# Finer interleaving of the adaLN modulation matmuls with the WKV chunk products: schedule list and tensor-engine steps

A Trainium2 kernel in raw Bass, reviewed for correctness before it was run.

## The reference

~~~python
import jax
import jax.numpy as jnp
from jax import lax
import numpy as np
D_MODEL = 1024
BATCH = 1
SEQ = 256
DEPTH = 2
DEC_BATCH = 8
DEC_SEQ = 1
PAST_LEN = 2048
PAGE_SIZE = 128
HEAD_SIZE = 64
N_HEADS = D_MODEL // HEAD_SIZE
DECAY_LORA = 64
AAA_LORA = 64
GATE_LORA = 128
CONV_WIDTH = 31
D_FF = ((8 * D_MODEL // 3 + 127) // 128) * 128
N_EXPERTS = 8
TOP_K = 2
D_FF_EXPERT = D_FF // 2
N_RWKV = (DEPTH + 1) // 2
N_CONV = DEPTH // 2
RMS_EPS = 1e-6
LN_EPS = 1e-5
GN_EPS = 64e-5
kernel_name = "rwkv7_conformer_conv_hybrid_adaln_step"
def rms_norm(x, g):
    xf = x.astype(jnp.float32)
    y = xf * lax.rsqrt(jnp.mean(xf * xf, axis=-1, keepdims=True) + RMS_EPS)
    return (y * g.astype(jnp.float32)).astype(x.dtype)
def adaln(c, w, b, n):
    p = jax.nn.silu(c) @ w + b
    return jnp.split(p, n, axis=-1)
def modulate(h, shift, scale):
    return h * (1 + scale[:, None, :]) + shift[:, None, :]
def rwkv7_time_mix(h, shift_prev, s0, mu, w_r, w_k, w_v, w_o, w0, w1, w2, a0, a1, a2,
                   g1, g2, k_k, k_a, r_k, lnx_g, lnx_b):
    B, T, D = h.shape
    f32 = jnp.float32
    h_prev = jnp.concatenate([shift_prev[:, None, :].astype(h.dtype), h[:, :-1]], axis=1)
    xx = h_prev - h
    xr, xw, xk, xv, xa, xg = [h + xx * mu[i] for i in range(6)]
    r = xr @ w_r
    k = xk @ w_k
    v = xv @ w_v
    w_raw = (w0 + jnp.tanh(xw @ w1) @ w2).astype(f32)
    log_decay = -jnp.exp(-jax.nn.softplus(-w_raw) - 0.5)
    a = jax.nn.sigmoid((a0 + (xa @ a1) @ a2).astype(f32))
    g = jax.nn.sigmoid(xg @ g1) @ g2
    def heads(t):
        return t.astype(f32).reshape(B, T, N_HEADS, HEAD_SIZE)
    kk = heads(k * k_k)
    kk = kk / jnp.maximum(jnp.sqrt(jnp.sum(kk * kk, axis=-1, keepdims=True)), 1e-12)
    k_eff = k.astype(f32) * (1 + (a - 1) * k_a.astype(f32))
    rh, kh, vh, ah = heads(r), heads(k_eff), heads(v), heads(a)
    decay = jnp.exp(heads(log_decay))
    def tm(t):
        return jnp.swapaxes(t, 0, 1)
    def step(S, inp):
        r_t, w_t, k_t, v_t, a_t, b_t = inp
        sa = jnp.einsum('bhij,bhj->bhi', S, a_t)
        S = S * w_t[:, :, None, :] + sa[..., None] * b_t[:, :, None, :] + v_t[..., None] * k_t[:, :, None, :]
        y = jnp.einsum('bhij,bhj->bhi', S, r_t)
        return S, y
    s_final, ys = lax.scan(step, s0.astype(f32),
                           (tm(rh), tm(decay), tm(kh), tm(vh), tm(-kk), tm(kk * ah)))
    y = jnp.swapaxes(ys, 0, 1)
    mean = jnp.mean(y, axis=-1, keepdims=True)
    var = jnp.mean(jnp.square(y - mean), axis=-1, keepdims=True)
    yn = ((y - mean) * lax.rsqrt(var + GN_EPS)).reshape(B, T, D) * lnx_g.astype(f32) + lnx_b.astype(f32)
    bonus = (jnp.sum(rh * kh * r_k.astype(f32), axis=-1, keepdims=True) * vh).reshape(B, T, D)
    out = ((yn + bonus).astype(h.dtype) * g) @ w_o
    return out, h[:, -1], s_final.astype(h.dtype)
def conformer_conv(h, buf, pw1_w, pw1_b, dw_w, dw_b, ln_g, ln_b, pw2_w, pw2_b):
    D = h.shape[-1]
    u = h @ pw1_w + pw1_b
    u = u[..., :D] * jax.nn.sigmoid(u[..., D:])
    full = jnp.concatenate([buf.astype(u.dtype), u], axis=1)
    z = lax.conv_general_dilated(full, dw_w[:, None, :].astype(u.dtype), window_strides=(1,),
                                 padding='VALID', dimension_numbers=('NWC', 'WIO', 'NWC'),
                                 feature_group_count=D) + dw_b
    zf = z.astype(jnp.float32)
    mean = jnp.mean(zf, axis=-1, keepdims=True)
    var = jnp.mean(jnp.square(zf - mean), axis=-1, keepdims=True)
    zn = ((zf - mean) * lax.rsqrt(var + LN_EPS) * ln_g.astype(jnp.float32) + ln_b.astype(jnp.float32)).astype(h.dtype)
    out = jax.nn.silu(zn) @ pw2_w + pw2_b
    return out, full[:, -(CONV_WIDTH - 1):, :]
def swiglu(h, w1, w3, w2):
    return (jax.nn.silu(h @ w1) * (h @ w3)) @ w2
def moe_swiglu(h, router_w, router_b, w1, w3, w2):
    logits = (h @ router_w + router_b).astype(jnp.float32)
    top_v, top_i = lax.top_k(logits, TOP_K)
    gates = jax.nn.softmax(top_v, axis=-1)
    combine = jnp.sum(jax.nn.one_hot(top_i, N_EXPERTS, dtype=jnp.float32) * gates[..., None], axis=-2)
    y = jnp.zeros_like(h)
    for e in range(N_EXPERTS):
        y = y + combine[..., e:e + 1].astype(h.dtype) * swiglu(h, w1[e], w3[e], w2[e])
    return y
def run_trunk(x, c, wkv0, shift0, conv0, shared, rw, cv, ffn, moe, fin):
    ada_w, ada_b, norm_mix_g, norm_ffn_g = shared
    wkv_out, shift_out, conv_out = [], [], []
    for i in range(DEPTH):
        j = i // 2
        sh1, sc1, gt1, sh2, sc2, gt2 = adaln(c, ada_w[i], ada_b[i], 6)
        h = modulate(rms_norm(x, norm_mix_g[i]), sh1, sc1)
        if i % 2 == 0:
            o, last, s = rwkv7_time_mix(h, shift0[j], wkv0[j], *[p[j] for p in rw])
            shift_out.append(last)
            wkv_out.append(s)
        else:
            o, buf = conformer_conv(h, conv0[j], *[p[j] for p in cv])
            conv_out.append(buf)
        x = x + gt1[:, None, :] * o
        h = modulate(rms_norm(x, norm_ffn_g[i]), sh2, sc2)
        if i % 2 == 0:
            f = swiglu(h, *[p[j] for p in ffn])
        else:
            f = moe_swiglu(h, *[p[j] for p in moe])
        x = x + gt2[:, None, :] * f
    final_g, final_ada_w, final_ada_b = fin
    sh, sc = adaln(c, final_ada_w, final_ada_b, 2)
    y = modulate(rms_norm(x, final_g), sh, sc)
    return y, jnp.stack(wkv_out), jnp.stack(shift_out), jnp.stack(conv_out)
def setup_inputs(seed: int = 0) -> dict:
    key = jax.random.key(seed)
    keys = jax.random.split(key, 64)
    cnt = [0]
    def nxt():
        cnt[0] += 1
        return keys[cnt[0] - 1]
    def nrm(shape, scale):
        return jax.random.normal(nxt(), shape, jnp.float32) * scale
    def unif(shape, lo, hi):
        return jax.random.uniform(nxt(), shape, jnp.float32, lo, hi)
    D = D_MODEL
    dinv = D ** -0.5
    A, C = N_RWKV, N_CONV
    inp = {}
    inp['x_prompt'] = nrm((BATCH, SEQ, D), 1.0)
    inp['x_sample'] = nrm((DEC_BATCH, DEC_SEQ, D), 1.0)
    inp['state_wkv'] = nrm((A, DEC_BATCH, N_HEADS, HEAD_SIZE, HEAD_SIZE), 0.3)
    inp['state_shift'] = nrm((A, DEC_BATCH, D), 1.0)
    inp['state_conv'] = nrm((C, DEC_BATCH, CONV_WIDTH - 1, D), 0.5)
    inp['c_prompt'] = nrm((BATCH, D), 1.0)
    inp['c_sample'] = nrm((DEC_BATCH, D), 1.0)
    inp['ada_w'] = nrm((DEPTH, D, 6 * D), 0.5 * dinv)
    inp['ada_b'] = nrm((DEPTH, 6 * D), 0.02)
    inp['norm_mix_g'] = 1.0 + nrm((DEPTH, D), 0.05)
    inp['norm_ffn_g'] = 1.0 + nrm((DEPTH, D), 0.05)
    inp['rw_mu'] = unif((A, 6, D), 0.0, 1.0)
    inp['rw_wr'] = nrm((A, D, D), dinv)
    inp['rw_wk'] = nrm((A, D, D), dinv)
    inp['rw_wv'] = nrm((A, D, D), dinv)
    inp['rw_wo'] = nrm((A, D, D), dinv)
    inp['rw_w0'] = unif((A, D), -5.5, -0.5)
    inp['rw_w1'] = nrm((A, D, DECAY_LORA), dinv)
    inp['rw_w2'] = nrm((A, DECAY_LORA, D), 0.1)
    inp['rw_a0'] = nrm((A, D), 0.1)
    inp['rw_a1'] = nrm((A, D, AAA_LORA), dinv)
    inp['rw_a2'] = nrm((A, AAA_LORA, D), 0.5 * AAA_LORA ** -0.5)
    inp['rw_g1'] = nrm((A, D, GATE_LORA), dinv)
    inp['rw_g2'] = nrm((A, GATE_LORA, D), GATE_LORA ** -0.5)
    inp['rw_kk'] = 0.85 + nrm((A, D), 0.05)
    inp['rw_ka'] = 1.0 + nrm((A, D), 0.05)
    inp['rw_rk'] = nrm((A, N_HEADS, HEAD_SIZE), 0.1)
    inp['rw_lnx_g'] = 1.0 + nrm((A, D), 0.05)
    inp['rw_lnx_b'] = nrm((A, D), 0.01)
    inp['cv_pw1_w'] = nrm((C, D, 2 * D), dinv)
    inp['cv_pw1_b'] = nrm((C, 2 * D), 0.01)
    inp['cv_dw_w'] = nrm((C, CONV_WIDTH, D), CONV_WIDTH ** -0.5)
    inp['cv_dw_b'] = nrm((C, D), 0.01)
    inp['cv_ln_g'] = 1.0 + nrm((C, D), 0.05)
    inp['cv_ln_b'] = nrm((C, D), 0.01)
    inp['cv_pw2_w'] = nrm((C, D, D), dinv)
    inp['cv_pw2_b'] = nrm((C, D), 0.01)
    inp['ffn_w1'] = nrm((A, D, D_FF), dinv)
    inp['ffn_w3'] = nrm((A, D, D_FF), dinv)
    inp['ffn_w2'] = nrm((A, D_FF, D), D_FF ** -0.5)
    inp['moe_router_w'] = nrm((C, D, N_EXPERTS), dinv)
    inp['moe_router_b'] = nrm((C, N_EXPERTS), 0.01)
    inp['moe_w1'] = nrm((C, N_EXPERTS, D, D_FF_EXPERT), dinv)
    inp['moe_w3'] = nrm((C, N_EXPERTS, D, D_FF_EXPERT), dinv)
    inp['moe_w2'] = nrm((C, N_EXPERTS, D_FF_EXPERT, D), D_FF_EXPERT ** -0.5)
    inp['final_g'] = 1.0 + nrm((D,), 0.05)
    inp['final_ada_w'] = nrm((D, 2 * D), 0.5 * dinv)
    inp['final_ada_b'] = nrm((2 * D,), 0.02)
    return inp
def reference(x_prompt, x_sample, state_wkv, state_shift, state_conv, c_prompt, c_sample,
              ada_w, ada_b, norm_mix_g, norm_ffn_g,
              rw_mu, rw_wr, rw_wk, rw_wv, rw_wo, rw_w0, rw_w1, rw_w2, rw_a0, rw_a1, rw_a2,
              rw_g1, rw_g2, rw_kk, rw_ka, rw_rk, rw_lnx_g, rw_lnx_b,
              cv_pw1_w, cv_pw1_b, cv_dw_w, cv_dw_b, cv_ln_g, cv_ln_b, cv_pw2_w, cv_pw2_b,
              ffn_w1, ffn_w3, ffn_w2,
              moe_router_w, moe_router_b, moe_w1, moe_w3, moe_w2,
              final_g, final_ada_w, final_ada_b):
    shared = (ada_w, ada_b, norm_mix_g, norm_ffn_g)
    rw = (rw_mu, rw_wr, rw_wk, rw_wv, rw_wo, rw_w0, rw_w1, rw_w2, rw_a0, rw_a1, rw_a2,
          rw_g1, rw_g2, rw_kk, rw_ka, rw_rk, rw_lnx_g, rw_lnx_b)
    cv = (cv_pw1_w, cv_pw1_b, cv_dw_w, cv_dw_b, cv_ln_g, cv_ln_b, cv_pw2_w, cv_pw2_b)
    ffn = (ffn_w1, ffn_w3, ffn_w2)
    moe = (moe_router_w, moe_router_b, moe_w1, moe_w3, moe_w2)
    fin = (final_g, final_ada_w, final_ada_b)
    b = x_prompt.shape[0]
    dt = x_prompt.dtype
    zero_wkv = jnp.zeros((N_RWKV, b, N_HEADS, HEAD_SIZE, HEAD_SIZE), dt)
    zero_shift = jnp.zeros((N_RWKV, b, D_MODEL), dt)
    zero_conv = jnp.zeros((N_CONV, b, CONV_WIDTH - 1, D_MODEL), dt)
    y_prompt, wkv_prompt, shift_prompt, conv_prompt = run_trunk(
        x_prompt, c_prompt, zero_wkv, zero_shift, zero_conv, shared, rw, cv, ffn, moe, fin)
    y_sample, wkv_sample, shift_sample, conv_sample = run_trunk(
        x_sample, c_sample, state_wkv, state_shift, state_conv, shared, rw, cv, ffn, moe, fin)
    return (y_prompt, y_sample, wkv_prompt, shift_prompt, conv_prompt, wkv_sample, shift_sample, conv_sample)
_drawn_inputs = setup_inputs
def setup_inputs(seed=0):
    import zlib
    import numpy as np
    out = dict(_drawn_inputs(seed))
    spreads = {}
    factors = {'rw_lnx_g': 5.383,
     'rw_lnx_b': 23.898,
     'cv_pw1_b': 5.704,
     'cv_dw_b': 8.0,
     'cv_ln_g': 3.858,
     'cv_ln_b': 36.889,
     'cv_pw2_b': 26.127,
     'moe_router_b': 14.717,
     'norm_ffn_g': 2.705}
    for name, (base, spread) in spreads.items():
        noise = np.random.default_rng([zlib.crc32(name.encode()), seed]).standard_normal(out[name].shape)
        drawn = base * np.exp(spread * noise) if base else spread * noise
        out[name] = jnp.asarray(drawn.astype(out[name].dtype))
    for name, factor in factors.items():
        out[name] = (out[name] * factor).astype(out[name].dtype)
    return out
~~~

## The kernel before

This version passed the check below.

Parts that the change does not touch are left out, as marked.

~~~python
from contextlib import ExitStack
import concourse.bass as bass
from concourse import mybir
F32 = mybir.dt.float32
I32 = mybir.dt.int32
ALU = mybir.AluOpType
ACT = mybir.ActivationFunctionType
AX = mybir.AxisListType.X
D = 1024
NB = D // 128
SEQ = 256
NS = 8
T = SEQ + NS
NC = 1 + NS
C = 64
NCH = SEQ // C
CW = 31
TAPS = 18
NG = 1
NV = 6
NF = 22
NE = 8
FE = 11
CAP = 96
NJ = NE + (2 * T) // CAP
BIG = 4096.0
RMS_EPS, LN_EPS, GN_EPS = 1e-6, 1e-5, 64e-5
DECAY = -0.6065306597126334
# ... lines 29 to 34 left out
NPAR = _n
SLOT = 2048
MSLOT = 3 * D
def plan_stream():
    plan = []
    for n, key in enumerate([("ada", n) for n in range(12)] + [("rkv", n) for n in range(12)]
                            + [("ada", n) for n in range(12, 56)] + [("g2", 0)] + [("wo", n) for n in range(4)]):
        plan.append((key, D if key[0] == "g2" else SLOT, n % 4))
    first = len(plan)
    order = list(range(4, 12)) + list(range(4))
    then = [("up", n) for n in range(NF)] + [("down", n) for n in range(2 * NB)]
    for n, key in enumerate(then):
        plan.append((key, FE * 128 if key[0] == "down" else SLOT, order[n % 12]))
    late = [s for s in (order[(len(then) + n) % 12] for n in range(12)) if s < 8]
    plan += [(("pw1", n), SLOT, late[n]) for n in range(8)]
    plan += [(("pw2", n), SLOT, 8 + n) for n in range(4)]
    return plan, first
def build(nc, io):
    ctx = ExitStack()
    with ctx:
        arena = ctx.enter_context(nc.sbuf_tensor("arena", [128, 53100], F32))
# ... lines 56 to 75 left out
        par = keep(NPAR)
        mod = keep(112, NC)
        ident = keep(128)
        ones = keep(128)
# ... lines 80 to 89 left out
        rtmp = keep(T)
        gain = keep(NB, NC)
        smt = keep(2, NB, NS)
        eps = keep(4)
        csil = keep(NB, NC)
        tg = keep(T)
        arow = keep(2, 512)
# ... lines 97 to 100 left out
        eidx = keep(16)
        shb = keep(NB, NC)
        shf = keep(NB, NS)
        rwt = keep(NB, NE)
# ... lines 105 to 127 left out
        sq1, sq2, sq3 = (at(sp0 + 384 + 1024 + 512 * n, NS, C) for n in range(3))
        ecl = at(sp0 + 384 + 2560, NB, NCH)
        assert sp0 + 384 + 2560 + 32 <= 53100
        yy = h[:, :, 1:T + 1]
# ... lines 132 to 149 left out
        NDG = (NF * T - 2 * T) // 128
# ... lines 151 to 177 left out
        jobf = at(mt0 + 556, 8)
        mx = at(mt0 + 564, 6)
        silm = at(mt0 + 644, 2, CAP)
        assert mt0 + 644 + 192 <= 53100, mt0 + 964
        jobi = ctx.enter_context(nc.sbuf_tensor("jobi", [1, 8], I32))
        bank = [ctx.enter_context(nc.psum_tensor(f"bank{n}", [128, 512], F32)) for n in range(8)]
        SEMS = """consts masks c_in csil par_in x_in lora_in shift_in conv_in router_in
            ada_mm ada_row ada_tr ada_ev square norm_sum norm_root norm_rstd gain hmul hadd hsamp hscaled
            xx xi kk_sq kk_root rk_prod p1_ready expc zeros
            e_P e_PT e_M32 e_M64 e_U1 e_NT e_QBT e_QKT e_U2 e_U3 e_T4 e_U4 e_T5 e_U5 e_U6
            e_P2 e_P2T e_P4 e_P4T e_P8 e_Btm e_Ktm e_Vtm e_W e_W2 e_X e_SA e_Y e_S0
            s_in s_out s_terms s_read s_fold s_sq3
            heads_ready gn_square gn_sum gn_root gn_rstd gn_mid gn_out ff_up ff_sil ff_h x_new glu_gate glu_mm conv_done tap tap_g tapped_g diag conv_mm conv_ev
            ln_mean ln_centered ln_square ln_root ln_scaled z_ready
            logits tokmajor tok_ev ranks_in ranked sel selg gath xe_ev w13 sil hev job y_ev sel_t selt_ev scat scat_ev
            curr curg x_job diff ediff joblist y_out shift_o wkv_o conv_o shb_ready
            table dve_chain pool_chain act_chain""".split()
        sems = {name: ctx.enter_context(nc.semaphore(name)) for name in SEMS}
        S = sems.__getitem__
        slot_in = [ctx.enter_context(nc.semaphore(f"slot_in{n}")) for n in range(12)]
        mslot_in = [ctx.enter_context(nc.semaphore(f"mslot_in{n}")) for n in range(FE)]
        cfull = [ctx.enter_context(nc.semaphore(f"chunk_bank_full{n}")) for n in range(4)]
        pfull = [ctx.enter_context(nc.semaphore(f"out_bank_full{n}")) for n in range(2)]
        pfree = [ctx.enter_context(nc.semaphore(f"out_bank_free{n}")) for n in range(2)]
        def wait(eng, name, val):
            if not (isinstance(val, int) and val <= 0):
                eng.wait_ge(sems[name], val)
        plan, n_first = plan_stream()
        piece_of, occupant, used = {}, {}, [0] * 12
        before = []
        for key, w, s in plan:
            used[s] += 1
            before.append(occupant.get(s))
            occupant[s] = key
            ring = ring1 if len(before) <= n_first else ring2
            piece_of[key] = (ring[s][:, 0:w], s, 16 * used[s])
        def pc(name, b, n=1):
            o = PCOL[name] + b
            return par[:, o:o + n]
        HEAD = """M MT X- half NT P2 P2T SA- ada QBT U2 P4 P4T half Y- S- ada QKT U3 P8 sample_a half Btm U4 Ktm
            ada Vtm T4 half W ada sample_b sample_a U5 half T5 ada W2 sample_b U6""".split()
        STEPS, n_ada, n_sa, n_sb = [], 6, 0, 0
        for c in range(NCH):
            for nm in HEAD:
                if nm in ("half", "ada"):
                    STEPS.append((nm, n_ada))
                    n_ada += (nm == "ada")
                elif nm == "sample_a":
                    STEPS.append((nm, n_sa))
                    n_sa += 1
                elif nm == "sample_b":
                    STEPS.append((nm, n_sb))
                    n_sb += 1
                elif nm[-1] != "-":
                    STEPS.append(("prod", c, nm))
                elif c:
                    STEPS.append(("prod", c - 1, nm[:-1]))
        STEPS += [("half", 26), ("prod", NCH - 1, "X"), ("ada", 26), ("prod", NCH - 1, "SA"), ("half", 27), ("g2",),
                  ("prod", NCH - 1, "Y"), ("prod", NCH - 1, "S"), ("ada", 27), ("ada", 28)]
        GORD = [st_[1:] for st_ in STEPS if st_[0] == "prod"]
        GK = {key: k for k, key in enumerate(GORD)}
        LAST = {"M": "P", "MT": "M64", "S": "S0"}
        def gbank(c, nm):
            k = GK[c, nm]
            return bank[2 + k % 4], k % 4, k // 4 + 1
        def gfree(c, nm):
            k = GK[c, nm] - 4
            if k < 0:
                return None
            c, nm = GORD[k]
            return "e_" + LAST.get(nm, nm), c + 1 + (nm == "S")
        PORD = []
        for nm, k in (("lw1", 1), ("la1", 1), ("lg1", 1), ("w", NB), ("a", NB), ("k", NB), ("r", 4), ("kks", NB), ("r", NB),
                      ("v", 4), ("bon", NB), ("v", NB), ("smp", 3 * NB), ("g2", NB), ("gnm", NB), ("gnb", NB), ("wo", NB),
                      ("up", NF), ("down", NB), ("pw1", NB), ("pw2", NB)):
            PORD += [(nm, n) for n in range(k) if (nm, n) not in PORD]
        PK = {key: k for k, key in enumerate(PORD)}
        def pbank(key):
            k = PK[key]
            return bank[k % 2], k % 2, k // 2 + 1
        def pwait_full(eng, key):
            eng.wait_ge(pfull[pbank(key)[1]], pbank(key)[2])
        def pwait_taken(eng, key):
            eng.wait_ge(pfree[pbank(key)[1]], pbank(key)[2])
        def consumed(eng, key):
            kind, n = key
            if kind == "ada":
                eng.wait_ge(S("ada_mm"), n + 1)
            elif kind == "rkv":
                pwait_full(eng, ("krv"[n // 4], 2 * (n % 4) + 1))
            elif kind in ("wo", "pw2"):
                pwait_full(eng, (kind, 2 * n + 1))
            elif kind == "g2":
                pwait_full(eng, ("g2", NB - 1))
            elif kind == "up":
                eng.wait_ge(S("ff_up"), n + 1)
            elif kind == "pw1":
                eng.wait_ge(S("glu_mm"), n + 1)
            elif kind == "down":
                pwait_full(eng, ("down", n // 2))
        DIAGS = sorted({CW * m for m in range(NB - NV)} | {q for q in range(NDG, CW * (NB - NV), NDG)})
        TAPS_V = []
        for n in range(NG, NV, 2):
            TAPS_V += [(n + q, w) for w in range(CW) for q in range(min(2, NV - n))]
        TAP_AT = {t: k for k, t in enumerate(TAPS_V)}
        SCAT = (6, 2, 3, 7)
        TOK = [(0, 128), (128, 256), (256, T)]
        block = ctx.enter_context(nc.Block())
        @block.sync
        def _(sp):
            sp.dma_start(csil[:, :, :], io["c"]).then_inc(S("c_in"), 16)
            for n, (key, w, s) in enumerate(plan):
                if before[n]:
                    consumed(sp, before[n])
                if n == n_first:
                    sp.wait_ge(cfull[gbank(NCH - 1, "S")[1]], gbank(NCH - 1, "S")[2])
                dst, _, _ = piece_of[key]
                src = io[key[0]] if key[0] == "g2" else io[key[0]][key[1]]
                sp.dma_start(dst, src).then_inc(slot_in[s], 16)
                if n == 1:
# ... lines 298 to 308 left out
            for f in range(FE):
                for s in range(12):
                    if s * SLOT < (f + 1) * MSLOT and f * MSLOT < (s + 1) * SLOT:
                        consumed(sp, last[s])
                if (f + 1) * MSLOT > 12 * SLOT:
                    pwait_full(sp, ("pw2", NB - 1))
                    sp.wait_ge(S("conv_o"), 32)
                sp.dma_start(ring3[f], io["moe"][f]).then_inc(mslot_in[f], 16)
            def stream(expert, j):
                for f in range(FE):
                    sp.wait_ge(S("job"), (j - 1) * FE + f + 1)
                    sp.dma_start(ring3[f], io["moe"][bass.ds(expert * FE + f, 1), :, :]
                                 .rearrange("a p n -> (a p) n")).then_inc(mslot_in[f], 16)
            with sp.Fori(1, NE) as j:
                stream(j, j)
            sp.wait_ge(S("joblist"), 1)
            extra = sp.value_load(jobi[0:1, 0:1], min_val=0, max_val=NJ - NE)
            with sp.If(extra > 0):
                with sp.Fori(0, extra) as m:
                    expert = sp.value_load(jobi[0:1, bass.ds(m + 1, 1)], min_val=0, max_val=NE - 1)
                    stream(expert, m + NE)
            for n in range(NB):
                sp.wait_ge(S("hadd"), 4 * NB + n + 1)
                sp.wait_ge(S("hsamp"), 5)
                sp.dma_start(io["y"][:, n, :], scr[:, n, :]).then_inc(S("y_out"), 16)
            sp.wait_ge(S("y_out"), 16 * NB)
            sp.wait_ge(S("shift_o"), 16)
            sp.wait_ge(S("wkv_o"), 16)
            sp.wait_ge(S("s_out"), 16 * NB)
            sp.wait_ge(S("conv_o"), 32)
        @block.tensor
        def _(pe):
            def arrived(key):
                dst, s, v = piece_of[key]
                pe.wait_ge(slot_in[s], v)
                return dst
            def pstart(key):
                b, i, u = pbank(key)
                if u > 1:
                    pe.wait_ge(pfree[i], u - 1)
                return b
            def pdone(key, ins):
                ins.then_inc(pfull[pbank(key)[1]], 1)
            def ada(n, parts=(0, 1)):
                if n < 28:
                    wait(pe, "ada_row", n)
                    for kh in parts:
                        w = arrived(("ada", 2 * n + kh)).rearrange("p (k c) -> p k c", k=4)
                        for kb in range(4):
                            k = 4 * kh + kb
                            ins = pe.matmul(bank[6][0:NC, :], csil[:, k, :], w[:, kb, :], start=(k == 0),
                                            stop=(k == NB - 1))
                        ins.then_inc(S("ada_mm"), 1)
                if n and n != 4 and 1 in parts:
                    m = n - 1
                    pe.wait_ge(S("ada_row"), m + 1)
                    wait(pe, "ada_ev", m)
                    for j in range(4):
                        o = (m % 2) * 4 * NC + j * NC
                        ins = pe.transpose(bank[7][:, o:o + NC], arow[0:NC, m % 2, j * 128:(j + 1) * 128],
                                           ident[0:NC, 0:NC])
                    ins.then_inc(S("ada_tr"), 1)
            sums = [0]
            def channel_sum(src, ready, blocks=range(NB), b=bank[7]):
                for z, k in enumerate(blocks):
                    ready(k)
                    ins = pe.matmul(b[:, 128:128 + T], ones, src[:, k, :], start=(z == 0), stop=(z == NB - 1))
                ins.then_inc(S("norm_sum"), 1)
            def squares(i):
                return lambda k: pe.wait_ge(S("square"), NB * (i - 1) + k + 1)
            def modulated(i):
                def ready(k):
                    pe.wait_ge(S("hadd"), NB * (i - 1) + k + 1)
                    if k == 0:
                        pe.wait_ge(S("hsamp"), i)
                return ready
            def dense(nm, keyf, rhs, blocks=range(NB), ready=None):
                for n in blocks:
                    b = pstart((nm, n))
                    w = arrived(keyf(n // 2)).rearrange("p (o k c) -> p o k c", o=2, k=NB)
                    for k in range(NB):
                        if ready and n == 0:
                            ready(k)
                        ins = pe.matmul(b[:, 0:T], w[:, n % 2, k, :], rhs(k), start=(k == 0), stop=(k == NB - 1))
                    pdone((nm, n), ins)
            def heads_sum(nm, src):
                for n in range(NB):
                    b = pstart((nm, n))
                    pdone((nm, n), pe.matmul(b[:, 0:T], bdones, src[:, n, :], start=True, stop=True))
            pe.wait_ge(S("csil"), 1)
            ada(0)
            pe.wait_ge(S("consts"), 1)
            ada(1)
# ... lines 402 to 406 left out
            for j in range(4):
                o = 4 * NC + j * NC
                ins = pe.transpose(bank[7][:, o:o + NC], arow[0:NC, 1, j * 128:(j + 1) * 128], ident[0:NC, 0:NC])
            ins.then_inc(S("ada_tr"), 1)
            ada(4)
            ada(5)
            pe.wait_ge(S("lora_in"), 32)
            for q, (nm, lo, hi) in enumerate((("lw1", 0, 64), ("la1", 64, 128), ("lg1", 128, 256))):
                b = pstart((nm, 0))
                pe.wait_ge(S("xi"), q + 1)
                o = b[64:128, 0:T] if nm == "la1" else b[0:hi - lo, 0:T]
                for k in range(NB):
                    ins = pe.matmul(o, lo1[:, k, lo:hi], xi[q % 2][:, k, :], start=(k == 0), stop=(k == NB - 1))
# ... lines 420 to 439 left out
            NEED = {
                "P2": ("PT", "P"), "P2T": ("PT", "P"), "U2": ("U1", "P2"), "P4": ("P2", "P2T"), "P4T": ("P2", "P2T"),
                "U3": ("U2", "P4"), "P8": ("P4", "P4T"), "U4": ("U3", "P8"), "T4": ("U4",), "W": ("M32", "T4"),
                "U5": ("U4", "W"), "T5": ("U5",), "W2": ("M64", "T5"), "U6": ("U5", "W2"), "X": ("NT", "S0", "Vtm"),
                "SA": ("U6", "X"), "Y": ("SA", "QBT", "QKT", "Vtm"), "S": ("Btm", "Ktm", "SA", "Vtm")}
            def tiles(c, nm):
                i = c % 2
                a, b, k, r = (v[:, :, C * c:C * c + C] for v in (btt, att, ktt, rt))
                return {
                    "M": [(a, b)], "MT": [(b, a)], "NT": [(k, a)], "QBT": [(b, r)], "QKT": [(k, r)],
                    "P2": [(pt_, p_)], "P2T": [(p_, pt_)], "U2": [(pp_, uu[i])], "P4": [(ppt, pp_)],
                    "P4T": [(pp_, ppt)], "U3": [(p4_, uu[i])], "P8": [(p4t, p4_)], "U4": [(pp_, uu[i])],
                    "W": [(m32, tt_)], "U5": [(ww_, uu[i])], "W2": [(m64, tt_)], "U6": [(ww_, uu[i])],
                    "X": [(a, s0st), (nt[i], vtm[i])], "SA": [(uu[i], xst)],
                    "Y": [(s0st, r), (sast, qbt[i]), (vtm[i], qkt[i])], "S": [(btm[i], sast), (ktm[i], vtm[i])]}[nm]
            def turned(c, nm):
                b, k, v = (v[:, :, C * c:C * c + C] for v in (att, ktt, vt))
                return {"Btm": b, "Ktm": k, "Vtm": v, "T4": uu[c % 2], "T5": uu[c % 2]}.get(nm)
            def prod(c, nm):
                b, i, u = gbank(c, nm)
                fr = gfree(c, nm)
                if fr:
                    pe.wait_ge(S(fr[0]), fr[1])
                if (c, nm) == (0, "Vtm"):
                    pwait_taken(pe, ("v", NB - 1))
                    pwait_taken(pe, ("v", NB - 2))
                if (c, nm) == (0, "M"):
                    pe.wait_ge(S("e_S0"), 1)
                for o_ in NEED.get(nm, ()):
                    pe.wait_ge(S("e_" + o_), c + 1)
                turn = turned(c, nm)
                pairs = [] if turn is not None else tiles(c, nm)
                for hp in range(NB):
                    for q in range(2):
                        p = slice(64 * q, 64 * q + 64)
                        o = b[p, C * hp:C * hp + C]
                        if turn is not None:
                            ins = pe.matmul(o, turn[p, hp, :], ident[p, p], start=True, stop=True)
                        for z, (l, r) in enumerate(pairs):
                            ins = pe.matmul(o, l[p, hp, :], r[p, hp, :], start=(z == 0), stop=(z == len(pairs) - 1))
                ins.then_inc(cfull[i], 1)
            for step in STEPS:
                if step[0] == "prod":
                    prod(step[1], step[2])
                elif step[0] == "half":
                    ada(step[1], (0,))
                elif step[0] == "g2":
                    w = arrived(("g2", 0))
                    for n in range(NB):
                        b = pstart(("g2", n))
                        pdone(("g2", n), pe.matmul(b[:, 0:T], w[:, n * 128:(n + 1) * 128], tg, start=True, stop=True))
                elif step[0] == "ada":
                    ada(step[1], (1,))
                elif step[0] == "sample_a":
                    hp = step[1]
                    for z in range(2):
                        b = pstart(("smp", 3 * hp + z))
                        pe.wait_ge(S("s_terms"), 2 * hp + z + 1)
                        pdone(("smp", 3 * hp + z), pe.matmul(b[:, :], bdones, (sq1, sq2)[z].rearrange("p a b -> p (a b)"),
                                                             start=True, stop=True))
                else:
                    hp = step[1]
                    b = pstart(("smp", 3 * hp + 2))
                    pe.wait_ge(S("s_read"), hp + 1)
                    pdone(("smp", 3 * hp + 2), pe.matmul(b[:, :], bdones, sq3.rearrange("p a b -> p (a b)"),
                                                         start=True, stop=True))
            pe.wait_ge(S("e_Y"), NCH)
            pe.wait_ge(S("s_fold"), NB)
            heads_sum("gnm", yy)
            pe.wait_ge(S("heads_ready"), 1)
            for n in range(NB):
                pe.wait_ge(S("gn_square"), n + 1)
                ins = pe.matmul(bank[6][0:16, 0:T], hsum[:, n, :], scr2[:, n, :], start=(n == 0), stop=(n == NB - 1))
            ins.then_inc(S("gn_sum"), 1)
            pe.wait_ge(S("gn_rstd"), 1)
            for n in range(NB):
                b = pstart(("gnb", n))
                pdone(("gnb", n), pe.matmul(b[:, 0:T], hrep[0:16, n, :], gsd[0:16, :], start=True, stop=True))
            dense("wo", lambda m: ("wo", m), lambda k: oo[:, k, :], ready=lambda k: pe.wait_ge(S("gn_out"), k + 1))
            channel_sum(scr, squares(2))
            def hidden(nm, keyf, count, taken, full, ready):
                for n in range(count):
                    b, b2 = pstart((nm, n)), bank[4 + n % 2]
                    wait(pe, taken, n - 1)
                    w = arrived(keyf(n)).rearrange("p (o k c) -> p o k c", o=2, k=NB)
                    for k in range(NB):
                        if n == 0:
                            ready(k)
                        ins = pe.matmul(b[:, 0:T], w[:, 0, k, :], h[:, k, 1:T + 1], start=(k == 0), stop=(k == NB - 1))
                    pdone((nm, n), ins)
                    for k in range(NB):
                        ins = pe.matmul(b2[:, 0:T], w[:, 1, k, :], h[:, k, 1:T + 1], start=(k == 0), stop=(k == NB - 1))
                    ins.then_inc(S(full), 1)
            hidden("up", lambda n: ("up", n), NF, "ff_h", "ff_up", modulated(2))
            for n in range(NB):
                b = pstart(("down", n))
                for hh in range(2):
                    w = arrived(("down", 2 * n + hh)).rearrange("p (k c) -> p k c", k=FE)
                    for k in range(FE):
                        if n == 0:
                            pe.wait_ge(S("ff_h"), FE * hh + k + 1)
                        ins = pe.matmul(b[:, 0:T], w[:, k, :], ff[:, FE * hh + k, :], start=(hh == 0 and k == 0),
                                        stop=(hh == 1 and k == FE - 1))
                pdone(("down", n), ins)
            channel_sum(scr, squares(3))
# ... lines 545 to 555 left out
            def convolved(k):
                if k < NG:
                    pe.wait_ge(S("tap_g"), (k + 1) * CW)
                elif k < NV:
                    pe.wait_ge(S("tap"), TAP_AT[k, CW - 1] + 1)
                else:
                    pe.wait_ge(S("conv_ev"), k - NV + 1)
            channel_sum(zz, convolved, list(range(NG, NV - 2)) + list(range(NV, NB)) + list(range(NG)) + [NV - 2, NV - 1])
# ... lines 564 to 654 left out
        def _(act):
            A = act.activation
# ... lines 657 to 662 left out
            def ada(n):
                if n >= 28:
                    return
                act.wait_ge(S("ada_mm"), 2 * n + 2)
                wait(act, "ada_tr", n - 1)
                A(arow[0:NC, n % 2, :], bank[6][0:NC, :], ACT.Copy).then_inc(S("ada_row"), 1)
            def norm(i, sums, shift, dst, after=None):
                if i == 5:
# ... lines 671 to 685 left out
            def root(i, sums):
                act.wait_ge(S("norm_sum"), sums)
                A(rtmp, bank[5 if i == 1 else 7][:, 128:128 + T], ACT.Sqrt, bias=eps[:, 0:1], scale=1.0 / D)\
                    .then_inc(S("norm_root"), 1)
            def shifted(i, shift, dst):
# ... lines 691 to 694 left out
            act.wait_ge(S("c_in"), 16)
            A(csil[:, :, :], csil[:, :, :], ACT.Silu).then_inc(S("csil"), 1)
            hk = lambda k: h[:, k, 1:T + 1]
            ada(0)
# ... lines 699 to 739 left out
            COPY = {"P2": pp_, "P2T": ppt, "P4": p4_, "P4T": p4t, "P8": pp_, "Btm": btm, "Ktm": ktm, "Vtm": vtm,
                    "T4": tt_, "T5": tt_, "W": ww_, "W2": ww_, "X": xst, "SA": sast}
            for step in STEPS:
                if step[0] == "ada":
                    ada(step[1])
                elif step[0] == "g2":
                    for n in range(NB):
                        pcopy(("g2", n), gg[:, n, :])
                elif step[0] == "sample_a":
                    for z in range(2):
                        key = ("smp", 3 * step[1] + z)
                        pcopy(key, (sq1, sq2)[z].rearrange("p a b -> p (a b)"), cols=512)
                elif step[0] == "prod":
                    _, c, nm = step
                    if nm in COPY or nm == "Y":
                        b, i, u = gbank(c, nm)
                        act.wait_ge(cfull[i], u)
                        dst = yy[:, :, C * c:C * c + C] if nm == "Y" else COPY[nm]
                        dst = dst[c % 2] if isinstance(dst, list) else dst
                        A(dst[:, :, :], b.rearrange("p (a b) -> p a b", a=NB), ACT.Copy).then_inc(S("e_" + nm), 1)
            act.wait_ge(S("e_S0"), NCH + 1)
            act.dma_start(io["wkv_out"], s0st[:, :, :]).then_inc(S("wkv_o"), 16)
            table(ACT.Sqrt)
# ... lines 763 to 812 left out
            def job(j):
                for f in range(FE):
                    act.wait_ge(S("w13"), j * FE + f + 1)
                    if f >= 2:
                        act.wait_ge(S("hev"), j * FE + f - 1)
                    else:
                        wait(act, "hev", j * FE + f - 1)
                    A(silm[:, f % 2, :], bank[f % 2][:, 0:CAP], ACT.Silu).then_inc(S("sil"), 1)
# ... lines 821 to 838 left out
        def _(dve):
# ... lines 840 to 844 left out
            TT, TS, STT = dve.tensor_tensor, dve.tensor_scalar, dve.scalar_tensor_tensor
# ... lines 846 to 849 left out
            def ada(n):
                if n:
                    m = n - 1
                    dve.wait_ge(S("ada_tr"), m + 1)
                    o = (m % 2) * 4 * NC
                    TT(mod[:, 4 * m:4 * m + 4, :], bank[7][:, o:o + 4 * NC].rearrange("p (a b) -> p a b", a=4),
                       bc(adab[:, 4 * m:4 * m + 4], NC), ALU.add).then_inc(S("ada_ev"), 1)
            adab = par[:, PCOL["ada_b"]:PCOL["ada_b"] + 112]
            def norm(i, shift, scale, g, dst, wide):
                dve.wait_ge(S("ada_ev"), 4 if i == 1 else 28)
                link(STT(gain[:, :, :], mod[:, scale:scale + NB, :], 1.0, bc(g, NC), ALU.add, ALU.mult))
                link(TT(smt[:, 0, :, :], x[:, :, SEQ:T], gain[:, :, 1:NC], ALU.mult))
                if i > 1:
                    dve.wait_ge(S("norm_root"), i)
                    link(dve.reciprocal(rstd, rtmp))
                for k in range(NB):
# ... lines 866 to 870 left out
                    if k == 1:
                        dve.wait_ge(S("hscaled"), i)
                        TT(wide, smt[:, 1, :, :], mod[:, shift:shift + NB, 1:NC], ALU.add).then_inc(S("hsamp"), 1)
            def residual(b, n, gate, done, bias=None):
                g0, gs = mod[:, gate + n, 0:1], mod[:, gate + n, 1:NC]
                if bias is None:
                    STT(x[:, n, 0:SEQ], b[:, 0:SEQ], g0, x[:, n, 0:SEQ], ALU.mult, ALU.add)
                    link(TT(smt[:, 0, n, :], b[:, SEQ:T], gs, ALU.mult))
                else:
                    TS(scr[:, n, 0:SEQ], b[:, 0:SEQ], bias, g0, ALU.add, ALU.mult)
                    link(STT(smt[:, 0, n, :], b[:, SEQ:T], bias, gs, ALU.add, ALU.mult))
# ... lines 882 to 951 left out
            TT(ktt[:, :, :], ktt[:, :, :], cum[:, :, :], ALU.mult)
            for c in range(NCH):
                dve.tensor_copy(ecl[:, :, c:c + 1], ex[:, :, C * c + C - 1:C * c + C])
            dve.memset(s0st[:, :, :], 0.0).then_inc(S("e_S0"), 1)
# ... lines 956 to 960 left out
            MASK = {"M": [(p_, m_p, "P")], "MT": [(pt_, m_pt, "PT"), (m32, m_32t, "M32"), (m64, m_64t, "M64")],
                    "NT": [(nt, m_su, "NT")], "QBT": [(qbt, m_iu, "QBT")], "QKT": [(qkt, m_iu, "QKT")]}
            for step in STEPS:
                if step[0] == "ada":
                    ada(step[1])
                elif step[0] == "sample_b":
                    hp = step[1]
                    key = ("smp", 3 * hp + 2)
# ... lines 969 to 972 left out
                    dve.tensor_reduce(yy[:, hp, SEQ:T], sq3[:, :, :], AX, ALU.add).then_inc(S("s_fold"), 1)
                elif step[0] == "prod":
                    _, c, nm = step
                    b, i, u = gbank(c, nm)
                    bv = b.rearrange("p (a b) -> p a b", a=NB)
                    if nm in MASK:
                        dve.wait_ge(cfull[i], u)
                        for dst, m, name in MASK[nm]:
                            dst = dst[c % 2] if isinstance(dst, list) else dst
                            TT(dst[:, :, :], bv, mid(m[:, 0:C], NB), ALU.mult).then_inc(S("e_" + name), 1)
                        if nm == "MT":
                            dve.wait_ge(S("e_PT"), c + 1)
                            TT(uu[c % 2][:, :, :], pt_[:, :, :], mid(id64, NB), ALU.add).then_inc(S("e_U1"), 1)
                    elif nm[0] == "U":
                        dve.wait_ge(S("e_U" + str(int(nm[1]) - 1)), c + 1)
                        dve.wait_ge(cfull[i], u)
                        TT(uu[c % 2][:, :, :], bv, uu[c % 2][:, :, :], ALU.add).then_inc(S("e_" + nm), 1)
                    elif nm == "S":
                        dve.wait_ge(cfull[i], u)
                        link(TT(s0st[:, :, :], bv, s0st[:, :, :], ALU.add))
                        TT(s0st[:, :, :], s0st[:, :, :], ecl[:, :, c:c + 1].to_broadcast([128, NB, C]), ALU.mult)\
                            .then_inc(S("e_S0"), 1)
                        dve.wait_ge(S("e_S0"), c + 2)
            dve.wait_ge(S("e_Y"), NCH)
            dve.wait_ge(S("s_fold"), NB)
            dve.wait_ge(S("ada_ev"), 28)
# ... lines 999 to 1004 left out
            for n in range(NB + 2):
# ... lines 1006 to 1012 left out
                if n >= 2:
                    if n == 2:
                        pwait_taken(dve, ("g2", NB - 1))
                        pwait_taken(dve, ("g2", NB - 2))
                    dve.wait_ge(S("gn_mid"), n - 1)
                    TT(oo[:, n - 2, :], oo[:, n - 2, :], gg[:, n - 2, :], ALU.mult).then_inc(S("gn_out"), 1)
# ... lines 1019 to 1043 left out
            def convolve(upto):
                for k in range(done[0], upto):
                    n, w = taps[k]
                    if w == 0:
                        pwait_taken(dve, ("pw1", n))
                        ins = TS(zz[:, n, 0:SEQ], upad[:, n, 0:SEQ], dwp[:, n, 0:1], pc("dw_b", n), ALU.mult, ALU.add)
                    else:
                        dve.wait_ge(S("tap"), TAP_AT[n, w - 1] + 1)
                        ins = STT(zz[:, n, 0:SEQ], upad[:, n, w:w + SEQ], dwp[:, n, w:w + 1], zz[:, n, 0:SEQ],
# ... lines 1053 to 1146 left out
            def job(j):
# ... lines 1148 to 1159 left out
                for n in range(NB):
                    dve.wait_ge(S("scat"), j * NB + n + 1)
                    b = bank[SCAT[n % 4]]
                    STT(x[:, n, 0:SEQ], b[:, 0:SEQ], mod[:, 88 + n, 0:1], x[:, n, 0:SEQ], ALU.mult, ALU.add)
                    TT(smt[:, 0, n, :], b[:, SEQ:T], mod[:, 88 + n, 1:NC], ALU.mult).then_inc(S("scat_ev"), 1)
                dve.wait_ge(S("scat_ev"), j * NB + NB)
                TT(x[:, :, SEQ:T], smt[:, 0, :, :], x[:, :, SEQ:T], ALU.add).then_inc(S("x_job"), 1)
# ... lines 1167 to 1177 left out
        def _(pool):
# ... lines 1179 to 1183 left out
            AS = pool.affine_select
            def where(out, src, base_, step, cm, op=ALU.is_ge, fill=0.0):
                pat = [[step, out.shape[1]]] if isinstance(step, int) else step
                link(AS(out=out, in_=src, compare_op=op, fill=fill, base=base_, pattern=pat, channel_multiplier=cm))
            pool.memset(ones, 1.0)
# ... lines 1189 to 1195 left out
            for q in range(2):
                link(pool.memset(bdones[64 * q:64 * q + 64, 64 * q:64 * q + 64], 1.0))
            for c in range(NCH):
                pool.memset(scanm[:, C * c:C * c + 1], 0.0)
            link(pool.memset(scanm[:, SEQ:T], 0.0))
# ... lines 1201 to 1252 left out
            ins.then_inc(S("heads_ready"), 1)
            for step in STEPS:
                if step[0] == "sample_a":
                    hp = step[1]
                    s = sst[hp % 2]
# ... lines 1258 to 1274 left out
            for q, end in zip(DIAGS, DIAGS[1:] + [CW * (NB - NV)]):
# ... lines 1276 to 1283 left out
                if q == DIAGS[0]:
                    for n in range(NG):
                        pwait_taken(pool, ("pw1", n))
                        for w in range(CW):
# ... lines 1288 to 1290 left out
                            pool.tensor_scalar(gtap[:, k % 2, :], upad[:, n, w:w + SEQ], pc("dw", k),
                                               pc("dw_b", n) if w == 0 else 0.0, ALU.mult, ALU.add)\
                                .then_inc(S("tapped_g"), 1)
                            pool.wait_ge(S("tapped_g"), k + 1)
                            z = zz[:, n, 0:SEQ]
                            if w == 0:
                                ins = pool.tensor_copy(z, gtap[:, k % 2, :])
                            else:
                                pool.wait_ge(S("tap_g"), k)
                                ins = TTp(z, z, gtap[:, k % 2, :], ALU.add)
# ... lines 1301 to 1309 left out
def _layout(np, a):
# ... lines 1311 to 1316 left out
    arr["pw2"] = pair(f["cv_pw2_w"][0])
    arr["g2"] = f["rw_g2"][0]
    both = lambda u, v: np.concatenate([_blocks(u).reshape(-1, 128, u.shape[0]), _blocks(v).reshape(-1, 128, v.shape[0])], 2)
    arr["up"] = both(f["ffn_w1"][0], f["ffn_w3"][0])
# ... lines 1321 to 1342 left out
_OUTS = {"y": (128, NB, T), "shift_out": (128, NB, NC), "wkv_out": (128, NB, C), "state_out": (NB, 128, NS, C),
         "convp": (128, NB, CW - 1), "convs": (128, NB * NS, CW - 1)}
def kernel(**inputs):
# ... lines 1346 to 1350 left out
    io = {k: nc.dram_tensor("in_" + k, a.shape, mybir.dt.from_np(a.dtype), kind="ExternalInput").ap()
          for k, a in arrays.items()}
    io.update({k: nc.dram_tensor("out_" + k, s, F32, kind="ExternalOutput").ap() for k, s in _OUTS.items()})
# ... lines 1354 to 1365 left out
~~~

## The change

The adaLN projections that fill tensor-engine gaps between the dependent chunk products are cut from halves (four K-blocks) into quarters (two K-blocks), so that filler work sits behind almost every product. A helper `ada_quarter` numbers the quarters from row group 6 and labels the last quarter of each group "ada", the step on which the scalar and vector engines evacuate the row and add the bias. The order of products, sample steps and weight pieces stays as it was. A last step transposes the final row group.

~~~diff
--- before.py
+++ after.py
@@ -213,16 +213,19 @@
             piece_of[key] = (ring[s][:, 0:w], s, 16 * used[s])
         def pc(name, b, n=1):
             o = PCOL[name] + b
             return par[:, o:o + n]
-        HEAD = """M MT X- half NT P2 P2T SA- ada QBT U2 P4 P4T half Y- S- ada QKT U3 P8 sample_a half Btm U4 Ktm
-            ada Vtm T4 half W ada sample_b sample_a U5 half T5 ada W2 sample_b U6""".split()
-        STEPS, n_ada, n_sa, n_sb = [], 6, 0, 0
+        HEAD = """M MT X- q NT q P2 P2T SA- q QBT q U2 q P4 P4T q Y- q S- q QKT q U3 q P8 sample_a q Btm q U4 q
+            Ktm q Vtm q T4 q W q sample_b sample_a U5 q T5 q W2 q sample_b U6 q""".split()
+        STEPS, quarter, n_sa, n_sb = [], 4 * 6, 0, 0
+        def ada_quarter():
+            nonlocal quarter
+            STEPS.append(("ada" if quarter % 4 == 3 else "quarter", quarter // 4, quarter % 4))
+            quarter += 1
         for c in range(NCH):
             for nm in HEAD:
-                if nm in ("half", "ada"):
-                    STEPS.append((nm, n_ada))
-                    n_ada += (nm == "ada")
+                if nm == "q":
+                    ada_quarter()
                 elif nm == "sample_a":
                     STEPS.append((nm, n_sa))
                     n_sa += 1
                 elif nm == "sample_b":
@@ -231,10 +234,14 @@
                 elif nm[-1] != "-":
                     STEPS.append(("prod", c, nm))
                 elif c:
                     STEPS.append(("prod", c - 1, nm[:-1]))
-        STEPS += [("half", 26), ("prod", NCH - 1, "X"), ("ada", 26), ("prod", NCH - 1, "SA"), ("half", 27), ("g2",),
-                  ("prod", NCH - 1, "Y"), ("prod", NCH - 1, "S"), ("ada", 27), ("ada", 28)]
+        for nm in "q q X q q SA q q g2 Y S q q".split():
+            if nm == "q":
+                ada_quarter()
+            else:
+                STEPS.append((nm,) if nm == "g2" else ("prod", NCH - 1, nm))
+        STEPS.append(("ada", 28, 3))
         GORD = [st_[1:] for st_ in STEPS if st_[0] == "prod"]
         GK = {key: k for k, key in enumerate(GORD)}
         LAST = {"M": "P", "MT": "M64", "S": "S0"}
         def gbank(c, nm):
@@ -348,19 +355,20 @@
                     pe.wait_ge(pfree[i], u - 1)
                 return b
             def pdone(key, ins):
                 ins.then_inc(pfull[pbank(key)[1]], 1)
-            def ada(n, parts=(0, 1)):
+            def ada(n, parts=range(4)):
                 if n < 28:
                     wait(pe, "ada_row", n)
-                    for kh in parts:
-                        w = arrived(("ada", 2 * n + kh)).rearrange("p (k c) -> p k c", k=4)
-                        for kb in range(4):
-                            k = 4 * kh + kb
-                            ins = pe.matmul(bank[6][0:NC, :], csil[:, k, :], w[:, kb, :], start=(k == 0),
+                    for p in parts:
+                        w = arrived(("ada", 2 * n + p // 2)).rearrange("p (k c) -> p k c", k=4)
+                        for kb in range(2):
+                            k = 2 * p + kb
+                            ins = pe.matmul(bank[6][0:NC, :], csil[:, k, :], w[:, k % 4, :], start=(k == 0),
                                             stop=(k == NB - 1))
-                        ins.then_inc(S("ada_mm"), 1)
-                if n and n != 4 and 1 in parts:
+                        if p % 2:
+                            ins.then_inc(S("ada_mm"), 1)
+                if n and n != 4 and 3 in parts:
                     m = n - 1
                     pe.wait_ge(S("ada_row"), m + 1)
                     wait(pe, "ada_ev", m)
                     for j in range(4):
@@ -480,17 +488,15 @@
                 ins.then_inc(cfull[i], 1)
             for step in STEPS:
                 if step[0] == "prod":
                     prod(step[1], step[2])
-                elif step[0] == "half":
-                    ada(step[1], (0,))
                 elif step[0] == "g2":
                     w = arrived(("g2", 0))
                     for n in range(NB):
                         b = pstart(("g2", n))
                         pdone(("g2", n), pe.matmul(b[:, 0:T], w[:, n * 128:(n + 1) * 128], tg, start=True, stop=True))
-                elif step[0] == "ada":
-                    ada(step[1], (1,))
+                elif step[0] in ("quarter", "ada"):
+                    ada(step[1], (step[2],))
                 elif step[0] == "sample_a":
                     hp = step[1]
                     for z in range(2):
                         b = pstart(("smp", 3 * hp + z))
~~~

## The check

The check is the build for the chip, then a run in the instruction-level simulator with its race detector on. The run must end, and the outputs must be finite and agree with the reference within bounds. The ways it can end:

A. it passes
B. a data race: two accesses to the same memory (SBUF, PSUM or DRAM) that nothing orders, a PSUM bank conflict among them
C. a semaphore race: a wait that different increments can meet, or an increment or clear that is not ordered with a wait and can change what the wait sees
D. deadlock or hang: instructions wait on each other for ever, whether the build finds the cycle, the simulator stops, or the run times out
E. NaN or inf turns up in an output or on the way
F. wrong values: finite, but they differ from the reference by more than the check allows
G. a read of memory that was never written or still holds another tile's data, or an access out of bounds
H. the build refuses the kernel: no space, an operand or instruction that the hardware rules do not allow, or a check of the builder such as low-precision accumulation
I. the chip stops the program with an error

## The review, before the run

**Quarter matmuls.** For p = 0..3, `k = 2 * p + kb` covers 0..7. The piece is `2 * n + p // 2` and the block in it is `k % 4`, so weights and `csil` blocks match. `start` falls on k = 0 and `stop` on k = 7. `if p % 2` gives two `ada_mm` increments per n, as ACT's `2 * n + 2` and SP's `consumed` (`n + 1` per piece) expect. Full calls use `range(4)`, which contains 3, so the transpose still runs. Safe.

**Bank 6 between quarters.** Products use banks 2-5 and smp/g2 use banks 0-1, so nothing else starts a group in bank 6 while one is open. `wait(pe, "ada_row", n)` keeps quarter 0 behind ACT's copy of the previous row. Safe.

**Order of the other steps.** With the fillers removed, both lists give the same products, and `sample_a`/`sample_b` keep their places. `GORD`, `gbank`, `gfree` and `PORD` are therefore unchanged. Pieces are consumed as ada 52, 53, 54, 55, g2, which is the plan order. The waits of the filler steps on PE refer to earlier steps, so they add no cycle. ACT, DVE and the pool engine ignore "quarter" steps.

**Count of quarters.** This place deserves the least trust. Row groups 6..27 need 22 × 4 = 88 quarters.
- The first line of `HEAD` has a `q` after X-, NT, SA-, QBT, U2, P4T, Y-, S-, QKT, U3, sample_a, Btm and U4: 13.
- The second line has one after Ktm, Vtm, T4, W, U5, T5, W2 and U6: 8.
- That is 21 per chunk and 84 over four chunks. The tail `q q X q q SA q q g2 Y S q q` adds 8, making 92.

`quarter` therefore runs from 24 to 115. Group 27 ends at quarter 111, right after X. The last four calls produce group 28: three "quarter" steps and `("ada", 28, 3)`. Then `STEPS.append(("ada", 28, 3))` adds that step a second time.

**What the extra steps do.** `if n < 28` skips the matmuls, so no missing piece is looked up and the build does not trip there. ACT's `ada` returns for n >= 28. The transpose branch, however, runs twice on PE with m = 27:
- The first pass waits for `ada_row` >= 28 and `ada_ev` >= 27, writes `bank[7][:, 36:72]`, and raises `ada_tr` to 28.
- The second pass has the same two waits, both already met. It writes the same columns again and raises `ada_tr` to 29.

DVE also runs `ada(28)` twice, each time behind `dve.wait_ge(S("ada_tr"), m + 1)`, that is 28. Its first `TT` may read `bank[7][:, 36:72]` once the first pass is done. Nothing makes PE's second pass wait for that read, since that would need `ada_ev` >= 28. Nothing makes either DVE read wait for the second pass, since that would need `ada_tr` >= 29. This is an unordered PSUM write against a read of the same bytes. The Trainium skill's PSUM page adds that two engines in one bank and quadrant at once is a hardware collision.

**Could it escape?** Both passes write the same values, so the numbers would stay right. DVE also has two 512-column operations of the S step before its read, so the accesses may not overlap in simulated time. A detector that looks only at overlap could miss it; one that asks which semaphore orders the two accesses should not.

**Semaphores.** `ada_tr` is raised only by PE in program order, so 28 is reached by one definite increment. `ada_ev` ends at 29, and the visible waits of 28 still hold. The second write of `mod[:, 108:112]` is by the same engine with the same values, but no wait or drain orders it behind the first.

**Numerics.** The K order within each accumulation is unchanged. Safe.

Chances: A 14%, B 77%, C 3%, D 2%, E 0.5%, F 1%, G 1%, H 1%, I 0.5%.

Forecast: B

## The result

The version failed with a data race.

~~~text
PsumBankConflict: PSUM bank conflict (core 0): DVE READ(bank7) and the earlier PE WRITE(bank7) both use PSUM bank 7, partitions 0-31, and nothing orders them: the earlier instruction is PE instruction #2548 and engine DVE is only synchronized with PE instructions through #2544. Two engines may not access one 2048-byte PSUM bank within the same 32-partition quadrant at the same time, reads included and whether or not their bytes overlap (here partitions 0-127 on PE and 0-127 on DVE): the bank is one single-ported RAM per partition and the hardware does not arbitrate. On trn2 the NEFF runs to completion and NRT reports TRAINIUM_NC_ERROR_TYPE_PSUM_COLLISION (NRT_EXEC_COMPLETED_WITH_ERR, code 1004), a colliding read can return corrupted data and a colliding Activation or DVE write is mostly dropped; measured for every pairing of a PE write, an Activation read or write and a DVE read or write in one block, clean across quadrants and across banks. Order the two with a semaphore wait, or put them on different banks. (neuron-cc's scheduler fences such pairs, in a pass concourse does not run; Tile serializes the accesses to each PSUM bank.)
Prior Instruction I-3860 :  PE Matmult out=[dt.float32@bank7_set+63:[[512, 128], [1, 9]]] in=[dt.float32@arena_set+5792:[[53100, 9], [1, 9]], dt.float32@arena_set+11220:[[53100, 9], [1, 128]]] start_tensor_calc=True stop_tensor_calc=True is_transpose=True tile_size=(32, 128) tile_position=(0, 0)  update:S[ada_tr]++1
Current Instruction I-7421 : DVE TensorTensor wait:S[ada_tr]>=28 out=[dt.float32@arena_set+5756:[[53100, 128], [1, 36]]] in=[dt.float32@bank7_set+36:[[512, 128], [1, 36]], dt.float32@arena_set+4340:[[53100, 128], [1, 4], [0, 9]]] op=AluOpType.add  update:S[ada_ev]++1
~~~

## The repair

A later version passed the same check. Against the failing version:

~~~diff
--- before.py
+++ after.py
@@ -209,19 +209,19 @@
             used[s] += 1
             before.append(occupant.get(s))
             occupant[s] = key
             ring = ring1 if len(before) <= n_first else ring2
             piece_of[key] = (ring[s][:, 0:w], s, 16 * used[s])
         def pc(name, b, n=1):
             o = PCOL[name] + b
             return par[:, o:o + n]
         HEAD = """M MT X- q NT q P2 P2T SA- q QBT q U2 q P4 P4T q Y- q S- q QKT q U3 q P8 sample_a q Btm q U4 q
-            Ktm q Vtm q T4 q W q sample_b sample_a U5 q T5 q W2 q sample_b U6 q""".split()
+            Ktm q Vtm q T4 q W q sample_b sample_a U5 q T5 q W2 sample_b U6 q""".split()
         STEPS, quarter, n_sa, n_sb = [], 4 * 6, 0, 0
         def ada_quarter():
             nonlocal quarter
             STEPS.append(("ada" if quarter % 4 == 3 else "quarter", quarter // 4, quarter % 4))
             quarter += 1
         for c in range(NCH):
             for nm in HEAD:
                 if nm == "q":
                     ada_quarter()
~~~

## Why

**The fault.** The change emits one filler step too many in each chunk, so the final transpose step is scheduled twice. These lines cause it:
- the new `HEAD`, with its `q` marks;
- the tail string `"q q X q q SA q q g2 Y S q q"`;
- the unconditional `STEPS.append(("ada", 28, 3))`.

**The count.** `quarter` starts at 24. Row groups 6 to 27 need 22 × 4 = 88 quarters, that is 24 to 111. `HEAD` holds 13 + 8 = 21 marks, so four chunks give 84, and the tail gives 8 more: 92 in all, 24 to 115.

Group 27 ends at quarter 111, just behind X. Quarters 112 to 115 belong to a group 28 that does not exist. Three become `("quarter", 28, …)` and the fourth becomes `("ada", 28, 3)`. The append then adds that same step again.

**What PE does.** `if n < 28` skips the matmuls, so the build finds nothing missing. Parts 0 to 2 of group 28 emit nothing. Part 3 enters `if n and n != 4 and 3 in parts:` with m = 27. It emits four transposes into columns 36 to 71 of bank 7, and the last of them raises `ada_tr`.

With two such steps, `ada_tr` reaches 28 after the first pass and 29 after the second. The second pass waits only for `ada_row` >= 28 and `ada_ev` >= 27, both already met.

**What DVE does.** `dve.wait_ge(S("ada_tr"), m + 1)` asks for 28 in both of its `ada(28)` steps. That orders DVE behind the first pass only.

**The message.** The message agrees:
- The DVE instruction carries `wait:S[ada_tr]>=28` and reads `bank7_set+36`, 36 columns.
- The PE instruction writes `bank7_set+63`, nine columns, and updates `ada_tr`. Since 63 = 36 + 3 × 9, it is the j = 3 transpose of an m = 27 pass.
- DVE is synchronized with PE through #2544, and the offender is #2548. The gap of four fits one extra pass of four transposes.

**The repair.** Its only changed line removes the `q` between `W2` and `sample_b`. `HEAD` now holds 20 marks, so the count is 80 + 8 = 88. The last generated step is `("ada", 27, 3)` and the appended one is the only `("ada", 28, 3)`.

The second pass is no longer emitted. `ada_tr` ends at 28, and DVE's wait covers every transpose before its read. This cures the fault: the conflicting writes are gone, rather than hidden from the detector. The removal also moves the quarters that follow to later gaps; that plays no part in the cure.

**What is not settled.** The run stopped at the race, so it shows no output values. Dropping the last four marks from the tail instead would also give 88; not run.

## On a chip

A collision is possible but not certain: the Trainium skill's PSUM page says that a TensorE write and a VectorE read in one bank and quadrant at the same time raise an error and can return wrong data, and no semaphore keeps the second pass away from the read. By the code, PE can issue that pass right behind the first, while DVE still has two S-step operations to do, so the two may well miss each other in time. Both passes transpose the same row, so without a time overlap the numbers should stay right; no chip run is shown.

## The review in hindsight

The review was right in both letter and mechanism. The deciding step was counting the marks instead of trusting the schedule: "That is 21 per chunk and 84 over four chunks", then 92 against the 88 needed. It then followed the surplus to the duplicated `("ada", 28, 3)` and saw that the `n < 28` guard hid the extra group from the build but left the transpose branch live.

It also set the wait value against the final count: DVE asks for `ada_tr` 28 while PE raises it to 29. That is the pair the tool printed, down to the `bank[7][:, 36:72]` columns. Its doubt about whether a detector might miss accesses that do not overlap in time was fair to raise, and it settled it the right way: the message speaks of what DVE "is only synchronized with", which is ordering and not overlap.

## What to carry to other kernels

When a schedule is re-cut into finer steps, count the filler marks over all trips and the tail, and compare the total with the work items they must cover. A guard such as `if n < 28` can swallow most of a surplus silently while another branch of the same function still runs. Then compare each semaphore's final count with the largest wait on it: an increment beyond that wait marks work that this semaphore does not order the waiter behind, so look for something else that does. A repeated write of identical values to PSUM is still a conflict with an unordered reader on another engine.
